# A change to a kernel

A Trainium2 kernel in raw Bass. Each change is traced through the code before it is run; then its result is given, and at the end why.

## The inputs

From the reference program:

~~~python
D_MODEL = 1024
BATCH = 1
SEQ = 512
DEPTH = 2
BRANCH_W = D_MODEL // 2
N_BRANCHES = 3
POOL_WINDOWS = (2, 4, 8, 16)
POOL_GROUPS = 4
POOL_GROUP_W = BRANCH_W // POOL_GROUPS
RET_HEADS = 4
RET_HEAD_DIM = BRANCH_W // RET_HEADS
RET_CHUNK = 128
ROPE_BASE = 10000.0
RWKV_HEAD_DIM = 64
RWKV_HEADS = BRANCH_W // RWKV_HEAD_DIM
RWKV_W_LORA = 64
RWKV_A_LORA = 64
RWKV_SHIFT_W = 3 * BRANCH_W + RWKV_W_LORA + RWKV_A_LORA
IN_SPLIT_SIZES = (BRANCH_W, BRANCH_W, BRANCH_W, BRANCH_W, BRANCH_W, BRANCH_W,
                  RWKV_SHIFT_W, BRANCH_W, N_BRANCHES * D_MODEL)
D_IN = sum(IN_SPLIT_SIZES)
NORM_EPS = 1e-6
RET_NORM_EPS = 1e-5
RWKV_NORM_EPS = 64e-5
D_MIX = D_MODEL
HEAD_DIM = 64
D_SC = D_MIX // 4
D_ATT = D_MIX // 2
D_CC = D_MIX // 4
N_Q_HEADS = D_ATT // HEAD_DIM
N_KV_HEADS = 2
GQA_GROUP = N_Q_HEADS // N_KV_HEADS
SC_WIDTH = 3
CC_WIDTH = 31
WINDOW = 128
BLOCK = 128
ROPE_THETA = 10000.0
D_FF = 2816
LN_EPS = 1e-5
ALPHA = (2.0 * DEPTH) ** 0.25
def setup_inputs(seed=0):
    out = dict(first_inputs(seed))
    for name, value in second_inputs(seed + 1).items():
        if name != "x":
            out[name + "_2"] = value
    return out
def setup_inputs(seed=0):
    import zlib
    import numpy as np
    out = dict(_drawn_inputs(seed))
    spreads = {}
    factors = {'b_ada': 4.332,
     'pool_scale': 3.501,
     'ret_norm_g': 6.714,
     'rwkv_w2': 7.247,
     'rwkv_a0': 7.234,
     'rwkv_k_k': 4.161,
     'rwkv_k_a': 4.036,
     'rwkv_ln_w': 6.194,
     'rwkv_ln_b': 40.415,
     'attn_sink_2': 8.0,
     'cc_conv_b_2': 8.0,
     'cc_ln_g_2': 8.0,
     'cc_ln_b_2': 8.0}
    for name, (base, spread) in spreads.items():
        noise = np.random.default_rng([zlib.crc32(name.encode()), seed]).standard_normal(out[name].shape)
        drawn = base * np.exp(spread * noise) if base else spread * noise
        out[name] = __import__('jax').numpy.asarray(drawn.astype(out[name].dtype))
    for name, factor in factors.items():
        out[name] = (out[name] * factor).astype(out[name].dtype)
    return out
~~~

## The kernel

This version passes the check below. Parts that the changes do not touch are left out, as marked.

~~~python
from contextlib import ExitStack
import itertools
import numpy as np
import concourse.bass as bass
from concourse import mybir
F32 = mybir.dt.float32
FR = mybir.dt.float32r
I32 = mybir.dt.int32
U32 = mybir.dt.uint32
ALU = mybir.AluOpType
ACT = mybir.ActivationFunctionType
AX = mybir.AxisListType
# ... lines 13 to 21 left out
KAPPA = float(np.exp(-0.5))
# ... lines 23 to 27 left out
        self.at = {}
    def add(self, key, name, index, spans):
        self.at[key] = len(self.pieces)
# ... lines 31 to 65 left out
def constants():
    p = np.arange(128)
    i = np.arange(512)
    out = {}
    out["ident"] = np.eye(128, dtype=np.float32)
    out["blk64"] = (p[:, None] // 64 == p[None, :] // 64).astype(np.float32)
    out["mean256"] = np.full((128, 128), 1.0 / 256, np.float32)
    half = 64
    fr = (np.float32(10000.0) ** (-np.arange(half, dtype=np.float32) / half)).astype(np.float32)
    sign = np.where(p < 64, -1.0, 1.0).astype(np.float32)
    out["misc"] = np.stack([fr[p % 64], sign], 1).astype(np.float32)
    lg = np.log1p(-(2.0 ** (-5.0 - np.arange(4))))
    away = 256.0 - (128 * np.arange(4)[None, :, None] + p[:, None, None])
    gv = np.exp(lg[None, None, :] * away)
    ge = 1e-5 * 128.0 * np.exp(2 * lg[None, None, :] * away)
# ... lines 81 to 87 stand in the diff
        second = p % (2 * n) >= n
        lm.append((p[:, None] // (2 * n) == p[second][None, :] // (2 * n)) & ~second[:, None])
    out["lmask"] = np.concatenate(lm, 1).astype(np.uint32)
    out["reset"] = np.broadcast_to((i % 128 != 0).astype(np.float32), (128, 512)).copy()
    cnt = np.stack([1.0 / np.minimum(i[:16] + 1, w) for w in POOLW]).reshape(-1)
    out["invcnt"] = np.broadcast_to(cnt.astype(np.float32), (128, 64)).copy()
    inv = (np.float32(10000.0) ** (-np.arange(32, dtype=np.float32) / 32)).astype(np.float32)
    ang = (i.astype(np.float32)[None, :] * inv[p % 32][:, None]).astype(np.float32).astype(np.float64)
    sg = np.where(p % 64 < 32, -1.0, 1.0)[:, None]
    both = np.stack([np.cos(ang[:64]), np.sin(ang[:64]) * sg[:64]])
    out["rtab"] = both.reshape(2, 64, 4, 128).transpose(3, 2, 0, 1).reshape(128, 512).astype(np.float32)
    j = np.arange(384)[None, :] - 128
    out["amask"] = np.where(np.abs(p[:, None] - j) <= 128, 0.0, -1e30).astype(np.float32)
    return out
def pack_units(units, inputs):
    out = np.empty((len(units), 128, 1024), np.float32)
    for n, (name, index, pieces) in enumerate(units):
# ... lines 105 to 111 left out
        at = 0
# ... lines 113 to 161 left out
def whole(gen, n=8):
    for i, _ in enumerate(gen, 1):
        if i % n == 0:
            yield
def weave(main, side, n):
    for i, _ in enumerate(main, 1):
# ... lines 168 to 171 left out
class Kernel:
# ... lines 173 to 194 left out
    def bank(self, key):
        return self.banks[self.bank_of[key]]
# ... lines 197 to 204 left out
    def memory(self):
# ... lines 206 to 211 left out
        self.ident = a("ident", 128)
# ... lines 213 to 224 left out
        self.G4 = self.alloc(cr, "G4", 2048)
        self.X, self.U, self.Y = (self.alloc(cr, n, 512) for n in ("X", "U", "Y"))
# ... lines 227 to 229 left out
        self.tmp = [a(f"tmp{i}", 512) for i in range(2)]
        self.banks = [ctx.enter_context(nc.psum_tensor(f"bank{i}", [128, 512], F32)) for i in range(8)]
        ca = ExitStack()
        b = lambda n, w, dt=F32, c=ca: self.alloc(c, n, w, dt)
        self.mrg = b("mrg", 4096)
# ... lines 235 to 241 stand in the diff
        cw = ExitStack()
        self.mh, self.ml = b("mh", 4096, FR, cw), b("ml", 4096, FR, cw)
        cw.close()
        self.AR, self.BH, self.VN = b("AR", 4096), b("BH", 2048), b("VN", 2048)
        cw = ExitStack()
# ... lines 247 to 256 left out
        self.vret, self.pt = b("vret", 2048, c=cw), b("pt", 1280, c=cw)
        self.qr, self.kr, self.sw = b("qr", 512, c=cw), b("kr", 512, c=cw), b("sw", 512, c=cw)
        self.onat, self.sgr = self.sw, b("sgr", 512, c=cw)
        self.cosr, self.sinr = b("cosr", 512, c=cw), b("sinr", 512, c=cw)
# ... lines 261 to 265 left out
        self.early = [x for y in (self.mrg, self.AR, self.BH, self.VN, self.KH, self.pt1) for x in
# ... lines 267 to 297 left out
HALF = lambda x, j: x[:, j * 512:(j + 1) * 512]
V4 = lambda x: x[:, :].rearrange("p (h n) -> p h n", h=4)
TIGHT = lambda x, n: x[:, 0:256].rearrange("p (h b n) -> p h b n", h=4, n=n)
FOUR_PART = lambda x, j, n: x[:, :].rearrange("p (h b two n) -> p h b two n", h=4, two=2, n=n)[:, :, :, j, :]
PART = lambda x, j, n: x.rearrange("p (b two n) -> p b two n", two=2, n=n)[:, :, j, :]
TRI = (0, 512, 896, 1152)
SIDE = (337, 321)
LEVELS = tuple(enumerate((2, 4, 8, 16, 32, 64)))
BLOCKS = tuple((nb, kvh, max(nb - 1, 0), min(nb + 2, 4) - max(nb - 1, 0)) for nb in range(4) for kvh in range(2))
class Lane:
# ... lines 308 to 315 left out
    def up(self, *keys):
        self.n += 1
        for key in keys:
            self.k.marks.put(key, self.name, self.n)
        return self.k.sem(self.name), 1
# ... lines 321 to 326 left out
    def wait_ge(self, *keys):
        if self.serial:
            self.reach(self.name, self.n)
        for key in keys:
            self.reach(*self.k.marks.of(key))
# ... lines 332 to 384 left out
    def chunks(self, l):
# ... lines 386 to 390 left out
        self.tail_end(l, 3, 1)
        yield
    def tail_end(self, l, c, g):
        pass
    def beside(self, l, early=0):
        wide = self.wide_conv(l)
        done = 0
        for n, _ in enumerate(self.conv_units(l), 1):
# ... lines 399 to 404 left out
ENGINES = ("pe", "dve", "act", "pool")
ALL = lambda name: tuple((name, e) for e in ENGINES)
class TensorE(Lane):
    serial = False
    def __init__(self, k, e, name):
        super().__init__(k, e, name)
        self.all4, self.ps = Rota([0, 1, 2, 3]), Rota([4, 5, 6, 7])
        self.main2, self.side2 = Rota([0, 1]), Rota([2, 3])
        self.side3, self.adas = Rota([0, 1, 2]), Rota([3])
    def bank(self, rota, key):
        slot = rota.take()
        if slot in self.k.slots:
            self.wait_ge(("free", self.k.slots[slot]))
        self.k.slots[slot] = key
        self.k.bank_of[key] = slot
        return self.k.banks[slot]
# ... lines 421 to 434 left out
    def three(self, out, ah, al, bh, bl, first, last):
        e = self.e
        e.matmul(out, ah, bh, start=first, stop=False, skip_group_check=True)
        e.matmul(out, ah, bl, start=False, stop=False, skip_group_check=True)
        return e.matmul(out, al, bh, start=False, stop=last, skip_group_check=True)
    def turn(self, bank, ins, key):
        for j, x in enumerate(ins):
            t = self.e.transpose(bank[:, j * 128:(j + 1) * 128], x, self.k.ident[:, :])
        return t.then_inc(*self.up(key))
    def gemm(self, keys, name, index, col, xh, xl, ready, rota, nk=8, pieces=None):
        wh, wl, i = self.unit(name, index, pieces or t_pieces(col, 0, nk, len(keys)))
        for g, key in enumerate(keys):
# ... lines 447 to 454 left out
    def halves(self, keys, name, index, pieces, st):
# ... lines 456 to 459 left out
        for hf in range(2):
            for n, (key, wh, wl, i, bank) in enumerate(jobs):
# ... lines 462 to 469 left out
    def tiles(self, keys, name, index, k0s, col, xh, xl, ready, rota, late):
        banks = [self.bank(rota, key) for key in keys]
        nk, held = 2 * len(k0s), []
        for ui, k0 in enumerate(k0s):
# ... lines 474 to 480 left out
            for q, ((u, wh, wl, i), j, t) in enumerate(order):
# ... lines 482 to 493 left out
    def to_hT_tile(self, st, t):
        k = self.k
        self.wait_ge(("x", st, t), ("ident",))
        x = k.xs if st[0] == "A" else k.xn
        for d4 in range(2):
            bank = self.bank(self.ps, ("hT", st, t, d4))
# ... lines 500 to 519 left out
    def turn_x(self, d):
        k = self.k
        bank = self.bank(self.ps, ("xT", d))
        self.wait_ge(*(("x", ("A", 0), t) for t in range(4)), ("ident",))
# ... lines 524 to 538 left out
    def ada(self, l, blocks):
        k = self.k
        for q in blocks:
            bank = self.bank(self.adas, ("ad", l, q))
            for ui in range(4):
                wh, wl, i = self.unit("w_ada", (l,), n_pieces(256 * ui, 512 * q))
                self.wait_ge(("c2",))
                for j in range(2):
                    d = 2 * ui + j
                    c = k.c2[:, 2 * d:2 * d + 2]
                    self.e.matmul(bank[0:2, :], c, HALF(wh, j), start=d == 0, stop=False, skip_group_check=True)
                    t = self.e.matmul(bank[0:2, :], c, HALF(wl, j), start=False, stop=d == 7, skip_group_check=True)
# ... lines 551 to 558 left out
    def rows(self, l):
        k = self.k
        for i in range(4):
            bank = self.bank(self.ps, ("row", l, i))
# ... lines 563 to 567 left out
    def layer_a(self, l, nxt):
# ... lines 569 to 580 left out
        self.at(("ch", l))
# ... lines 582 to 592 left out
    def pool(self, l):
        k = self.k
        for g in range(5):
# ... lines 596 to 599 left out
            if g:
                bank = self.bank(self.ps, ("pd", l, g - 1))
# ... lines 602 to 639 left out
    def retention(self, l):
        k = self.k
        for h in range(5):
# ... lines 643 to 656 left out
            if h < 4:
                yield from self.proj(l, ("rg", l, h), 2560 + h * 128, self.side3)
                for j in range(4):
                    bank = self.bank(self.side3, ("rs", l, h, j))
                    self.wait_ge(("rot", l, h, 0), ("rot", l, h, 1))
                    self.e.matmul(bank[:, 0:512 - 128 * j], k.kr[:, j * 128:(j + 1) * 128], k.qr[:, j * 128:512], start=True,
                                  stop=True).then_inc(*self.up(("rs", l, h, j)))
# ... lines 664 to 666 left out
    def retain(self, l, h):
        k = self.k
        bank = self.bank(self.side3, ("ro", l, h))
        for i in range(4):
            for j in range(i + 1):
                self.wait_ge(("rp", l, h, j), ("rpc", l, h, j), ("rvv", l, j))
                at = TRI[j] + (i - j) * 128
                t = self.e.matmul(bank[:, i * 128:(i + 1) * 128], k.pt[:, at:at + 128], k.vret[:, j * 512 + h * 128:j * 512 + (h + 1) * 128],
                                  start=j == 0, stop=j == i, skip_group_check=True)
        t.then_inc(*self.up(("ro", l, h)))
    def rwkv(self, l):
# ... lines 678 to 682 left out
        for p in range(4):
            bank = self.bank(self.ps, ("ww", l, p))
# ... lines 685 to 692 left out
            bank = self.bank(self.ps, ("wA", l, p))
# ... lines 694 to 703 left out
            bank = self.bank(self.ps, ("wqt", l, p))
            self.wait_ge(("wqb", l, p), ("ident",))
# ... lines 706 to 708 left out
            bank = self.bank(self.ps, ("wvt", l, p))
            self.wait_ge(("wvv", l, p))
            self.turn(bank, [RT[2][:, c * 128:(c + 1) * 128] for c in range(4)], ("wvt", l, p))
    def per_head(self, key, x):
        bank = self.bank(self.ps, key)
        sel = self.k.blk64[:, :].rearrange("p (b n) -> p b n", b=2)[:, :, 0]
        for c in range(4):
            t = self.e.matmul(bank[:, 2 * c:2 * c + 2], x[:, c * 128:(c + 1) * 128], sel, start=True, stop=True,
                              skip_group_check=True)
        t.then_inc(*self.up(key))
    def four(self, bank, lhs, rhs, key):
        for i in range(4):
            t = self.e.matmul(bank[:, i * 64:(i + 1) * 64], lhs(i), rhs(i), start=True, stop=True, skip_group_check=True)
        t.then_inc(*self.up(key))
    def chunk(self, l, c, g):
        k, e = self.k, self.e
        at, last = (l, c, g), (l, c - 1 + g, 1 - g)
# ... lines 726 to 740 stand in the diff
            self.wait_ge(("ident",))
            self.turn(bank, [KB[:, p * 512 + c * 128:p * 512 + (c + 1) * 128] for p in (2 * g, 2 * g + 1)], ("cn", name, at))
        yield
        blk = lambda x: (lambda i: x[:, i * 128:(i + 1) * 128])
        for lv, n in LEVELS:
# ... lines 746 to 754 stand in the diff
            self.wait_ge(("cyy", at, lv))
            self.four(bank, blk(Y), lambda i, n=n: PART(U[:, i * 128:(i + 1) * 128], 1, n), ("cw", at, lv))
            yield
            if lv == 0 and (c or g):
                self.tail(*last)
        S0 = k.SP
        vn = lambda h: k.VN[:, c * 512 + h * 64:c * 512 + (h + 1) * 64]
        def from_state(bank, j):
            self.wait_ge(("cs", at))
            for t in range(2):
                a = k.AR[:, (2 * g + t) * 1024 + j * 512 + c * 128:(2 * g + t) * 1024 + j * 512 + (c + 1) * 128]
# ... lines 766 to 771 stand in the diff
            t = e.matmul(bank[:, i * 64:(i + 1) * 64], G4[:, i * 512 + 256:i * 512 + 384], vn(h), start=c == 0, stop=True,
                         skip_group_check=True)
        t.then_inc(*self.up(("cW", at)))
        yield
        bank = self.bank(self.ps, ("cS", at))
        self.wait_ge(("cWW", at), ("cu", at, 6))
        self.four(bank, blk(U), lambda i: Y[:, i * 64:(i + 1) * 64], ("cS", at))
        yield
        SA = lambda i: Y[:, 256 + i * 64:320 + i * 64]
        if c < 3:
            bank = self.bank(self.ps, ("cK", at))
            self.wait_ge(("cnn", "BN", at), ("cnn", "KN", at), ("cSA", at))
            for i, (h, p, q) in enumerate(heads):
                o = bank[q:q + 64, (p - 2 * g) * 64:(p - 2 * g) * 64 + 64]
                e.matmul(o, k.BN[:, i * 64:(i + 1) * 64], SA(i), start=True, stop=False, skip_group_check=True)
                t = e.matmul(o, k.KN[:, i * 64:(i + 1) * 64], vn(h), start=False, stop=True, skip_group_check=True)
            t.then_inc(*self.up(("cK", at)))
        bank = self.bank(self.ps, ("cY", at))
# ... lines 790 to 792 left out
        for i, (h, p, q) in enumerate(heads):
            o = bank[:, i * 64:(i + 1) * 64]
            e.matmul(o, G4[:, i * 512 + 128:i * 512 + 256], SA(i), start=c == 0, stop=False, skip_group_check=True)
            t = e.matmul(o, G4[:, i * 512 + 384:i * 512 + 512], vn(h), start=False, stop=True, skip_group_check=True)
        t.then_inc(*self.up(("cY", at)))
        yield
    def tail(self, l, c, g):
        k = self.k
        bank = self.bank(self.ps, ("cT", (l, c, g)))
        self.wait_ge(("cyn", (l, c, g)))
        self.turn(bank, [k.YN[:, 0:128], k.YN[:, 128:256], k.X[:, 256:384], k.X[:, 384:512]], ("cT", (l, c, g)))
    def w_out(self, l, nxt):
        k = self.k
        for half in range(2):
            keys = [("wo", l, half, t) for t in range(4)]
            for n, _ in enumerate(self.tiles(keys, "w_out", (l,), [0, 256, 512, 768], 512 * half, k.mh, k.ml,
                                             lambda d: (("mh", l, d), ("ml", l, d)), (self.ps, self.all4)[half], (1, 4)[half])):
# ... lines 810 to 822 left out
    def project(self, name, l, k0s, xh, xl, ready, st, nxt):
        self.at(("pj", st))
        self.mark(("hlast", nxt))
        for half in range(2):
            keys = [("pj", st, half, t) for t in range(4)]
            for n, _ in enumerate(self.tiles(keys, name, (l,), k0s, 512 * half, xh, xl, ready, (self.ps, self.all4)[half],
# ... lines 829 to 833 left out
    def mixer(self, l):
# ... lines 835 to 839 left out
        for t in range(4):
            bank = self.bank(self.all4, ("q", l, t))
            for u, (wh, wl, i) in enumerate(units):
# ... lines 843 to 853 left out
        for t in range(4):
            if t % 2 == 0:
                bank = self.bank(self.main2, ("kv", l, t // 2))
            for u, (wh, wl, i) in enumerate(units):
# ... lines 858 to 874 left out
    def turn_q(self, l, t):
        k = self.k
        bank = self.bank(self.ps, ("qt", l, t))
        self.wait_ge(("qn", l, t))
        self.turn(bank, [k.qn[t % 2][:, n * 128:(n + 1) * 128] for n in range(4)], ("qt", l, t))
    def turn_k(self, l, a):
        k = self.k
        bank = self.bank(self.ps, ("kt", l, a))
# ... lines 883 to 895 left out
    def wide_conv(self, l):
# ... lines 897 to 899 left out
        bank = self.bank(self.ps, ("cm", l))
# ... lines 901 to 905 left out
        bank = self.bank(self.ps, ("cv", l))
# ... lines 907 to 913 left out
        for at in BLOCKS:
# ... lines 915 to 920 left out
    def scores(self, l, nb, kvh, k0, nk):
        k = self.k
        for i in range(4):
            h, q = 4 * kvh + i, 64 * kvh
            bank = self.bank(self.ps, ("as", l, nb, h))
# ... lines 926 to 929 left out
    def values(self, l, nb, kvh, k0, nk):
        k = self.k
        at = (l, nb, kvh)
        n0 = 4 * (2 * nb + kvh)
        out = self.bank(self.main2, ("ao", at))
        def turned(i):
            bank = self.bank(self.ps, ("at", at, i))
            self.wait_ge(("ap", at, i), ("ident",))
# ... lines 938 to 942 left out
        for i in range(4):
# ... lines 944 to 946 left out
            for j in range(nk):
                t = self.e.matmul(out[:, h * 64:(h + 1) * 64], pT[:, j * 128:(j + 1) * 128],
                                  k.v2[:, (k0 + j) * 128 + kvh * 64:(k0 + j) * 128 + kvh * 64 + 64], start=j == 0,
                                  stop=j == nk - 1, skip_group_check=True)
# ... lines 951 to 954 left out
        if kvh:
            bank = self.bank(self.ps, ("aot", l, nb))
            self.wait_ge(("aon", l, nb, 1))
            self.turn(bank, [k.ao[:, i * 128:(i + 1) * 128] for i in range(4)], ("aot", l, nb))
class VectorE(Lane):
    at_steps = (2, 6)
    def tt(self, o, a, b, op):
        return self.e.tensor_tensor(o, a, b, op)
# ... lines 963 to 976 left out
    def program(self):
# ... lines 978 to 981 left out
        c2 = k.c2[:, :].rearrange("p (d two) -> p d two", two=2)
# ... lines 983 to 1005 left out
    def angles(self):
        k = self.k
        pos, turns = HALF(k.mrg, 7), k.sgr[:, :]
        self.wait_ge(("pos",))
        self.e.tensor_copy(pos, HALF(k.mrg, 6).bitcast(I32)).then_inc(*self.up())
        yield
        self.wait_ge(("misc",))
        self.ts(pos, pos, k.misc[:, 0:1], None, ALU.mult).then_inc(*self.up())
        yield
        big = 12582912.0
        c1 = 6.28125
        c2 = float(np.float32(2 * np.pi - c1))
# ... lines 1018 to 1024 stand in the diff
            self.wait_ge()
            self.ts(turns, turns, big, None, ALU.add).then_inc(*self.up())
            self.wait_ge()
            self.ts(turns, turns, big, None, ALU.subtract).then_inc(*self.up())
            yield
            self.wait_ge()
            self.stt(ang, turns, -c1, pos, ALU.mult, ALU.add).then_inc(*self.up())
            yield
            self.wait_ge()
            self.stt(ang, turns, -c2, ang, ALU.mult, ALU.add).then_inc(*self.up())
            yield
            self.wait_ge()
            self.stt(ang, turns, -c3, ang, ALU.mult, ALU.add).then_inc(*self.up())
            yield
            self.wait_ge()
            self.ts(ang, ang, float(off * 2 * np.pi), pi, ALU.add, ALU.min).then_inc(*self.up())
            self.wait_ge()
            self.ts(ang, ang, -pi, None, ALU.max).then_inc(*self.up(("ang", i)))
# ... lines 1043 to 1050 left out
    def first(self):
# ... lines 1052 to 1055 left out
        two = lambda x, d: x.rearrange("p (a b) -> p a b", a=2)[:, :, d:d + 1]
        low = lambda d: self.lower(HALF(k.hl, d), k.RT[d][:, :], HALF(k.hh, d), [("hd", d), ("vd", d)], [("ld", d)])
        for d in range(8):
# ... lines 1059 to 1062 left out
            self.tt(two(mod[:, 0:16], d), two(mod[:, 0:16], d), two(k.cols[:, ba:ba + 16], d), ALU.add).then_inc(*self.up())
# ... lines 1064 to 1088 left out
    def rows(self, l):
        k = self.k
        for i in range(4):
            c = 16 + 4 * i if i < 2 else 4 * i - 8
            self.wait_ge(("ident",), *([("row", l, i - 2)] if i > 1 else []))
            self.tt(V4(k.tmp[i % 2]), k.ident[:, :].unsqueeze(1).broadcast_to([128, 4, 128]),
                    k.mod[l][:, c:c + 4].unsqueeze(2).broadcast_to([128, 4, 128]), ALU.mult).then_inc(*self.up(("dg", l, i)))
            yield
    def modulate(self, st, t):
# ... lines 1098 to 1100 left out
        self.stt(xs, k.x_tile(t), k.stat[:, 4 + t:5 + t], k.KH[:, 0:1024], ALU.mult, ALU.mult).then_inc(*self.up())
        self.wait_ge(("rowc", st[1], 3))
        self.tt(xs, xs, k.KH[:, 1024:2048], ALU.add).then_inc(*self.up(("x", st, t)))
    def layer_a(self, l, nxt):
# ... lines 1105 to 1115 left out
        self.at(("ch", l))
# ... lines 1117 to 1164 left out
    def branch(self, l, n, gates):
        k = self.k
        for m2 in range(4):
            for m in (2 * m2, 2 * m2 + 1):
                if m >= gates:
                    yield from self.gate_unit(l, n, m)
            yield from self.steps()
            for m in (2 * m2, 2 * m2 + 1):
# ... lines 1173 to 1179 stand in the diff
                    self.wait_ge()
                    self.tt(acc, acc, s, ALU.add).then_inc(*self.up(("bt", l, n, m)))
                if n == 2 and m:
                    self.lower(HALF(k.ml, m - 1), HALF(k.mrg, m - 1), HALF(k.mh, m - 1), [("mh", l, m - 1)], [("ml", l, m - 1)])
        if n == 2:
            self.lower(HALF(k.ml, 7), HALF(k.mrg, 7), HALF(k.mh, 7), [("mh", l, 7)], [("ml", l, 7)])
# ... lines 1186 to 1195 left out
    def rope(self, l, h, j):
# ... lines 1197 to 1200 left out
        bank = k.bank(key)
        self.wait_ge(key, *((("rot", l, 0), ("rot", l, 1)) if l else (("sin", 0),)), *ALL(("ch", l)),
                     *([("rs", l, h - 1, 3)] if h else []))
        self.tt(dst, bank[:, :], k.cosr[:, :], ALU.mult).then_inc(*self.up())
        self.tt(sw[0:64, :], bank[64:128, :], k.sinr[64:128, :], ALU.mult).then_inc(*self.up())
        self.tt(sw[64:128, :], bank[0:64, :], k.sinr[0:64, :], ALU.mult).then_inc(*self.up(("free", key)))
        self.wait_ge()
        self.tt(dst, dst, sw, ALU.add).then_inc(*self.up(("rot", l, h, j)))
    def retained(self, l):
# ... lines 1210 to 1212 left out
        for t in range(4):
            key = ("rv", l, t)
            self.wait_ge(key, ("gam",), *ALL(("ch", l)))
            self.tt(V4(HALF(k.vret, t)), V4(k.bank(key)), k.gam[:, 4 * t:4 * t + 4].unsqueeze(2).broadcast_to([128, 4, 128]),
                    ALU.mult).then_inc(*self.up(("rvv", l, t), ("free", key)))
    def retention(self, l):
        k = self.k
        if l == 0:
            drain(self.spare)
            self.wait_ge(("sin", 1))
            self.ts(k.sinr[:, :], k.sinr[:, :], k.misc[:, 1:2], -1.0, ALU.mult, ALU.mult).then_inc(*self.up(("tab",)))
        for h in range(5):
# ... lines 1225 to 1237 left out
                self.lower(HALF(k.ol, h - 1), k.sgr[:, :], HALF(k.oh, h - 1), [("oh", l, 1, h - 1)], [("ol", l, 1, h - 1)])
            if h < 4:
                yield from self.steps()
                self.wait_ge(("rgs", l, h))
                self.tt(k.sgr[:, :], k.bank(("rg", l, h))[:, :], k.sgr[:, :], ALU.mult).then_inc(
# ... lines 1243 to 1249 stand in the diff
        self.at(("rd", l))
    def spread(self, l, h):
        st, ob = self.k.stat, self.k.bank(("ro", l, h))
        for i in range(4):
            self.wait_ge(("ro", l, h))
# ... lines 1255 to 1271 left out
    def rwkv(self, l):
# ... lines 1273 to 1276 left out
        for p in range(4):
# ... lines 1278 to 1290 left out
            self.tt(c4, c4, e4[:, 12:16].unsqueeze(2).broadcast_to([128, 4, 128]), ALU.subtract).then_inc(*self.up())
# ... lines 1292 to 1301 left out
            AR = k.AR[:, p * 1024:(p + 1) * 1024]
            self.wait_ge(("wE", l, p))
            self.tt(AR[:, 512:1024], r, E1, ALU.mult).then_inc(*self.up())
# ... lines 1305 to 1320 left out
            self.tt(HALF(k.KH, p), kt, E2, ALU.mult).then_inc(*self.up())
# ... lines 1322 to 1331 left out
            self.e.tensor_copy(q.rearrange("p (h n) -> p h n", h=8), k.nq[:, :].unsqueeze(2).broadcast_to([128, 8, 64])).then_inc(
# ... lines 1333 to 1340 left out
            self.stt(AR[:, 0:512], kk, -1.0, E3, ALU.mult, ALU.mult).then_inc(*self.up(("wE3", l, p)))
# ... lines 1342 to 1344 left out
            self.tt(HALF(k.BH, p), kk, E2, ALU.mult).then_inc(*self.up())
# ... lines 1346 to 1354 left out
    def rwkv_out(self, l):
        k = self.k
        for p in range(4):
            y = HALF(k.KH, p)
            self.wait_ge(("cyo", (l, 3, p // 2)), ("ogz", l, p))
            self.tt(y, y, HALF(k.ogs, p), ALU.mult).then_inc(*self.up(("oy", l, p)))
            if p:
                self.lower(HALF(k.ol, p - 1), HALF(k.KH, p - 1), HALF(k.oh, p - 1), [("oh", l, 2, p - 1)], [("ol", l, 2, p - 1)])
        self.lower(HALF(k.ol, 3), HALF(k.KH, 3), HALF(k.oh, 3), [("oh", l, 2, 3)], [("ol", l, 2, 3)])
    def chunk(self, l, c, g):
# ... lines 1365 to 1388 stand in the diff
            self.wait_ge(("cw", at, lv), ("lmask",))
            if n < 32:
                m = (k.lmask[:, lv * 64:(lv + 1) * 64].rearrange("p (b n) -> p b n", n=n)
                     .unsqueeze(1).broadcast_to([128, 4, nb, n]))
                e.copy_predicated(FOUR_PART(U, 1, n), m, TIGHT(wb, n)).then_inc(
                    *self.up(("cu", at, lv + 1), ("free", ("cw", at, lv))))
            else:
                for b in range(nb):
                    s = 2 * n * b
                    self.wait_ge()
# ... lines 1399 to 1407 stand in the diff
        spt = k.SP[:, :].rearrange("p (t j v) -> p t j v", t=2, j=2)
        if c == g == 0:
            self.wait_ge()
            e.memset(k.SP[:, :], 0.0).then_inc(*self.up())
        for j in range(2) if c else ():
            q = slice(64 * j, 64 * j + 64)
            self.wait_ge()
            self.tt(spt[q, :, j, :], st[q, :, :], bc(0)[q, :, :], ALU.mult).then_inc(*self.up(*([("cs", at)] if j else [])))
# ... lines 1416 to 1430 left out
        y4, n4, q4 = v4(k.bank(("cY", at))), v4(k.YN), v4(k.X)
        hs = k.hs
        self.wait_ge(("cY", at))
# ... lines 1434 to 1436 left out
        self.wait_ge(*([("cT", last)] if c or g else []))
        self.tt(n4, y4, hs[:, 0:4].unsqueeze(2).broadcast_to([128, 4, 64]), ALU.subtract).then_inc(*self.up(("free", ("cY", at))))
# ... lines 1439 to 1444 left out
        self.tt(k.X[:, 256:512].rearrange("p (h n) -> p h n", h=4), vn,
                k.bon[:, c * 8 + 4 * g:c * 8 + 4 * g + 4].unsqueeze(2).broadcast_to([128, 4, 64]), ALU.mult).then_inc(*self.up())
        yield
    def tail(self, l, c, g):
        k = self.k
        n4 = V4(k.YN)
        self.wait_ge(("crs", (l, c, g)))
        self.tt(n4, n4, k.hs[:, 8:12].unsqueeze(2).broadcast_to([128, 4, 64]), ALU.mult).then_inc(*self.up(("cyn", (l, c, g))))
    def tail_end(self, l, c, g):
        k = self.k
        key = ("cT", (l, c, g))
        y = k.KH[:, 2 * g * 512:(2 * g + 2) * 512].rearrange("p (t n) -> p t n", t=2)[:, :, c * 128:(c + 1) * 128]
        self.wait_ge(("ckh", (l, c, g)))
        self.tt(y, y, k.bank(key)[:, 256:512].rearrange("p (t n) -> p t n", t=2), ALU.add).then_inc(
            *self.up(("cyo", (l, c, g)), ("free", key)))
# ... lines 1460 to 1578 left out
    def mixer(self, l):
# ... lines 1580 to 1582 left out
        self.wait_ge(*ALL(st))
# ... lines 1584 to 1604 left out
    def turned_by(self, o, tm, x, cs, sn):
        two = lambda y, j: y.rearrange("p a h (two n) -> p a h two n", two=2)[:, :, :, j, :]
        self.tt(o, x, cs, ALU.mult).then_inc(*self.up())
        for j in range(2):
            self.wait_ge()
            self.tt(two(tm, j), two(x, 1 - j), two(sn, j), ALU.mult).then_inc(*self.up())
        self.wait_ge()
    def rope_q(self, l, t):
        k = self.k
        heads = lambda y: y[:, :].rearrange("p (a h n) -> p a h n", a=1, h=8)
        tab = lambda j: k.rtab[:, 128 * t + 64 * j:128 * t + 64 * j + 64].rearrange("p (a h n) -> p a h n", a=1, h=1).broadcast_to(
            [128, 1, 8, 64])
        o, x = heads(k.qn[t % 2]), heads(k.bank(("q", l, t)))
        self.wait_ge(("q", l, t), ("rtab", l), *([("qt", l, t - 2)] if t > 1 else []))
        self.turned_by(o, heads(k.qs), x, tab(0), tab(1))
        self.tt(o, o, heads(k.qs), ALU.add).then_inc(*self.up(("qn", l, t), ("free", ("q", l, t))))
    def rope_k(self, l, a):
        k = self.k
        heads = lambda y: y.rearrange("p (t h n) -> p t h n", t=2, h=2)
        tab = lambda j: k.rtab[:, 256 * a:256 * a + 256].rearrange("p (t c h n) -> p t c h n", t=2, c=2, h=1)[:, :, j, :, :].broadcast_to(
            [128, 2, 2, 64])
        o, tm = heads(k.kn[a][:, :]), heads(k.qs[:, 0:256])
# ... lines 1627 to 1690 left out
        for at in BLOCKS:
# ... lines 1692 to 1722 left out
    def values(self, l, nb, kvh, k0, nk):
        k = self.k
        at = (l, nb, kvh)
# ... lines 1726 to 1730 left out
        self.tt(k.ao[:, o].rearrange("p (h n) -> p h n", h=4), k.bank(("ao", at))[:, o].rearrange("p (h n) -> p h n", h=4),
                s[:, 16:20].unsqueeze(2).broadcast_to([128, 4, 64]), ALU.mult).then_inc(
# ... lines 1733 to 1738 left out
class ScalarE(Lane):
    at_steps = (0, 4)
    def act(self, o, a, f, bias=0.0, scale=1.0, **kw):
        return self.e.activation(o, a, f, bias=bias, scale=scale, **kw)
# ... lines 1743 to 1746 left out
    def program(self):
# ... lines 1748 to 1752 left out
        self.e.copy(k.c2[:, :].rearrange("p (d two) -> p d two", two=2)[:, :, 0], k.cact[:, 0:8]).then_inc(*self.up(("c2h",)))
# ... lines 1754 to 1796 left out
    def rows(self, l):
        k = self.k
        for i in range(4):
            key = ("row", l, i)
            self.wait_ge(key, *([("ol", l - 1, 2, 3)] if l else []))
            self.e.copy(HALF(k.KH, i), k.bank(key)[:, :]).then_inc(*self.up(("rowc", l, i), ("free", key)))
            yield
    def layer_a(self, l, nxt):
# ... lines 1805 to 1814 left out
        self.at(("ch", l))
# ... lines 1816 to 1826 left out
    def gate_unit(self, l, n, m):
# ... lines 1828 to 1830 left out
        if n == 2:
            self.wait_ge(key, *ALL(("rd", l)))
# ... lines 1833 to 1836 left out
        self.act(o, k.bank(key)[:, :], ACT.Sigmoid).then_inc(*self.up(("bs", l, n, m), ("free", key)))
# ... lines 1838 to 1856 left out
    def branch(self, l, n, gates):
        k = self.k
        for m2 in range(4):
# ... lines 1860 to 1863 left out
            if n == 2:
                for m in (2 * m2, 2 * m2 + 1):
                    self.wait_ge(("bt", l, 2, m), ("cY", (l, 3, 1)))
                    self.e.copy(HALF(k.mh, m), HALF(k.mrg, m)).then_inc(*self.up(("mh", l, m)))
    def last_gates(self, l):
        for m in range(8):
            yield from self.gate_unit(l, 2, m)
    def out_gates(self, l):
        k = self.k
        for p in range(4):
            yield from self.steps()
            key = ("og", l, p)
# ... lines 1876 to 1881 stand in the diff
        k = self.k
        for h in range(5):
            yield from self.steps() if h < 4 else self.gate_unit(l, 1, 0)
            yield from self.steps() if h < 4 else self.gate_unit(l, 1, 1)
            if h:
                self.wait_ge(("ry", l, h - 1), *ALL(("ch", l)))
                self.e.copy(HALF(k.oh, h - 1), k.sgr[:, :]).then_inc(*self.up(("oh", l, 1, h - 1)))
            if h < 4:
                yield from self.steps()
                key = ("rg", l, h)
                self.wait_ge(key, *ALL(("ch", l)), *([("ol", l, 1, h - 1)] if h else []))
                self.act(k.sgr[:, :], k.bank(key)[:, :], ACT.Sigmoid).then_inc(*self.up(("rgs", l, h)))
                for j in range(4):
                    if j < 3:
                        key = ("rs", l, h, j)
                        n = 512 - 128 * j
                        self.wait_ge(key, ("rp", l, h, j))
                        self.e.copy(k.pt[:, TRI[j] + 128:TRI[j] + n], k.bank(key)[:, 128:n]).then_inc(
# ... lines 1900 to 1905 left out
    def shifted(self, key, mu, before):
        k = self.k
        self.wait_ge(key, *before)
        self.act(k.PP[:, 1:513], k.bank(key)[:, :], ACT.Identity, scale=mu).then_inc(*self.up(("ppc", key)))
    def rwkv(self, l):
# ... lines 1911 to 1916 left out
        last = ("wa", l)
        for p in range(4):
# ... lines 1919 to 1937 left out
            self.shifted(("wr", l, p), mu("mu_r"), [("pp", last)])
# ... lines 1939 to 1952 left out
            last = ("wv", l, p)
            for _ in range(5):
                yield
            key = ("wvt", l, p)
            vn = k.VN[:, :].rearrange("p (c q n) -> p c q n", c=4, q=4)[:, :, p, :]
# ... lines 1958 to 1970 stand in the diff
            self.wait_ge(("oy", l, p), ("by", l, 1, 7))
            self.e.copy(HALF(k.oh, p), HALF(k.KH, p)).then_inc(*self.up(("oh", l, 2, p)))
    def chunk(self, l, c, g):
        k = self.k
        at, last = (l, c, g), (l, c - 1 + g, 1 - g)
        X, Y = k.X, k.Y
        before = [("cY", last), ("cvar", last)] if c or g else ALL(("ch", l))
        yield
        for name, o in (("BN", k.BN), ("KN", k.KN)):
            key = ("cn", name, at)
            self.wait_ge(key, *before)
            self.e.copy(o[:, :], k.bank(key)[:, 0:256]).then_inc(*self.up(("cnn", name, at), ("free", key)))
        yield
        for lv, n in LEVELS:
            key = ("ct", at, lv)
            self.wait_ge(key, *before)
            self.e.copy(TIGHT(X, n), FOUR_PART(k.bank(key), 0, n)).then_inc(*self.up(("cx", at, lv), ("free", key)))
            yield
            key = ("cy", at, lv)
            self.wait_ge(key, ("cz", l))
            self.e.copy(FOUR_PART(Y, 0, n), TIGHT(k.bank(key), n)).then_inc(*self.up(("cyy", at, lv), ("free", key)))
            yield
            yield
            if lv == 0 and (c or g):
                self.tail(*last)
# ... lines 1996 to 2004 left out
    def tail(self, l, c, g):
        k = self.k
        key = ("cT", (l, c, g))
        for j in range(2):
            p = 2 * g + j
            self.wait_ge(key)
            self.act(k.KH[:, p * 512 + c * 128:p * 512 + (c + 1) * 128], k.bank(key)[:, j * 128:(j + 1) * 128], ACT.Identity,
# ... lines 2012 to 2045 left out
    def ffn(self, l, name, nxt):
# ... lines 2047 to 2050 left out
        for m in range(NFF):
# ... lines 2052 to 2058 left out
            self.wait_ge(key, *([("fl", st, m - 2)] if m > 1 else ALL(st)))
# ... lines 2060 to 2077 left out
    def mixer(self, l):
# ... lines 2079 to 2081 left out
        self.wait_ge(*ALL(st))
# ... lines 2083 to 2166 left out
        for at in BLOCKS:
# ... lines 2168 to 2177 left out
        at = (l, nb, kvh)
# ... lines 2179 to 2187 left out
    def values(self, l, nb, kvh, k0, nk):
        k = self.k
        at = (l, nb, kvh)
        n0 = 4 * (2 * nb + kvh)
        def turned(i):
            g, u = divmod(n0 + i - 3, 4)
            before = [("av", (l, g // 2, g % 2), u)] if g >= 0 else []
            self.wait_ge(("at", at, i), *before)
# ... lines 2196 to 2210 left out
class Pool(Lane):
# ... lines 2212 to 2222 left out
    def program(self):
# ... lines 2224 to 2228 left out
        self.load(k.gmask[:, :], A["gmask"], ("gmask",))
# ... lines 2230 to 2242 left out
    def layer_a(self, l, nxt):
# ... lines 2244 to 2259 left out
        self.wait_ge(*ALL(("ch", l)))
# ... lines 2261 to 2269 left out
        self.wait_ge(*ALL(("out", l)))
# ... lines 2271 to 2274 left out
        if l == DEPTH - 1:
            self.wait_ge(*ALL(("wo", l)))
# ... lines 2277 to 2296 left out
    def retention(self, l):
        k, st = self.k, self.k.stat
        for h in range(5):
            yield from self.steps(8)
            if h == l == 0:
                self.wait_ge(("sin", 0), ("tab",))
# ... lines 2303 to 2323 left out
    def rows(self, st, l, ln):
        k, A = self.k, self.k.A
        self.at(("pj", st))
        self.wait_ge(*ALL(("pj", st)))
# ... lines 2328 to 2337 left out
    def mixer(self, l):
# ... lines 2339 to 2341 left out
        self.wait_ge(*ALL(st))
# ... lines 2343 to 2346 left out
        for x, at, n in ((k.ccp, 0, 15), (k.ccp, 527, 32), (k.ccp, 1071, 17), (k.scp, 0, 1), (k.scp, 513, 32), (k.scp, 1057, 31)):
# ... lines 2348 to 2367 left out
        at, m = (1 + 2 * d, 2) if k.plan is not None else (0, 1)
# ... lines 2369 to 2428 left out
        at = 0
# ... lines 2430 to 2450 left out
~~~

## The check

Each version is built for the chip and then run in the instruction-level simulator with its race detector on. The run must end, and the outputs must be finite and agree with the reference within bounds. A version can fail by a data race, a semaphore race, a deadlock, NaN or inf, wrong values, a read of memory that it has not written, or a refusal by the build. The simulator fills memory that was never written with NaN and refuses most reads of bytes that still belong to an earlier tile. The race detector takes semaphore waits and drains, with what follows from them, as order. Queue order serves between TensorE's matmuls and transposes, except in the row-tile case below; on another engine it does not order a compute instruction's write after an earlier compute instruction's read, whatever the distance. It also counts as data races, when nothing orders them, two engines on one PSUM bank and 32-partition quadrant, reads included; two matmuls from different row tiles of one tiling mode into one bank and quadrant; and two Pool instructions in which different Q7 cores both read or both write the same 16 partitions, the cores being counted from each operand's start partition. A wait on an engine's compute instruction covers its earlier compute instructions. Most reads of SBUF or PSUM bytes last written under another tensor's name are refused, padding included.

## Change 1, to the kernel above

~~~diff
--- before.py
+++ after.py
@@ -81,7 +81,7 @@
     out["decay"] = np.concatenate([gv.reshape(128, 16), ge.transpose(0, 2, 1).reshape(128, 16)], 1).astype(np.float32)
     s, t = p[:, None], p[None, :]
     strict, incl = (s < t), (s <= t)
-    out["gmask"] = np.concatenate([strict, incl], 1).astype(np.float32)
+    out["gmask"] = np.concatenate([incl, strict, incl], 1).astype(np.float32)
     out["m1"] = ((s // 2 == t // 2) & (s < t)).astype(np.float32)
     lm = []
     for n in (2, 4, 8, 16):
@@ -235,7 +235,7 @@
         self.gate = b("gate", 1024)
         self.ones = b("ones", 128)
         self.gam, self.wcnt, self.bon = b("gam", 32), b("wcnt", 64), b("bon", 32)
-        self.gmask, self.m1, self.lmask = b("gmask", 256), b("m1", 128), b("lmask", 256, U32)
+        self.gmask, self.m1, self.lmask = b("gmask", 384), b("m1", 128), b("lmask", 256, U32)
         self.em, self.st, self.hs = b("em", 64), b("st", 256), b("hs", 12)
         self.SP, self.YN = b("SP", 256), b("YN", 256)
         self.KH = b("KH", 2048)
@@ -726,15 +726,15 @@
         cs = slice(c * 128, (c + 1) * 128)
         G4, X, U, Y = k.G4, k.X, k.U, k.Y
         heads = [(4 * g + i, (4 * g + i) // 2, 64 * (i % 2)) for i in range(4)]
+        part = lambda x, p, q, j: x[q:q + 64, (2 * p + j) * 512 + c * 128:(2 * p + j) * 512 + (c + 1) * 128]
+        both = lambda p, q: k.AR[q:q + 64, p * 1024:(p + 1) * 1024].rearrange("p (two n) -> p two n", two=2)[:, :, cs]
+        left = lambda KB, p, q: KB[q:q + 64, p * 512 + c * 128:p * 512 + (c + 1) * 128]
+        bank = self.bank(self.ps, ("cg", at))
+        self.wait_ge(*ALL(("ch", l)))
         for i, (h, p, q) in enumerate(heads):
-            bank = self.bank(self.ps, ("cg", at, i))
-            self.wait_ge(*ALL(("ch", l)))
-            ar = k.AR[q:q + 64, p * 1024:(p + 1) * 1024].rearrange("p (two n) -> p two n", two=2)[:, :, cs]
-            for j, KB in enumerate((k.BH, k.KH)):
-                o = bank[:, 256 * j:256 * j + 256].rearrange("p (two n) -> p two n", two=2)
-                t = e.matmul(o, KB[q:q + 64, p * 512 + c * 128:p * 512 + (c + 1) * 128], ar, start=True, stop=True,
-                             skip_group_check=True)
-            t.then_inc(*self.up(("cg", at, i)))
+            t = e.matmul(bank[:, i * 128:(i + 1) * 128], left(k.BH, p, q), part(k.AR, p, q, 0), start=True, stop=True,
+                         skip_group_check=True)
+        t.then_inc(*self.up(("cg", at)))
         yield
         for KB, name in ((k.BH, "BN"), (k.KH, "KN")):
             bank = self.bank(self.ps, ("cn", name, at))
@@ -746,9 +746,15 @@
             bank = self.bank(self.ps, ("ct", at, lv))
             self.wait_ge(("cu", at, lv))
             self.turn(bank, [U[:, i * 128:(i + 1) * 128] for i in range(4)], ("ct", at, lv))
+            if 0 < lv < 5:
+                h, p, q = heads[lv - 1]
+                bank = self.bank(self.ps, ("ck", at, lv))
+                e.matmul(bank[:, 0:128], left(k.BH, p, q), part(k.AR, p, q, 1), start=True, stop=True, skip_group_check=True)
+                e.matmul(bank[:, 128:384].rearrange("p (two n) -> p two n", two=2), left(k.KH, p, q), both(p, q), start=True, stop=True,
+                         skip_group_check=True).then_inc(*self.up(("ck", at, lv)))
             yield
             bank = self.bank(self.ps, ("cy", at, lv))
-            self.wait_ge(("cx", at, lv))
+            self.wait_ge(("cx", at, lv), ("cG0", at))
             self.four(bank, lambda i: G4[:, i * 512:i * 512 + 128], lambda i: X[:, i * 64:(i + 1) * 64], ("cy", at, lv))
             yield
             bank = self.bank(self.ps, ("cw", at, lv))
@@ -766,6 +772,7 @@
                 e.matmul(bank[:, t * 128:(t + 1) * 128], a, S0[:, t * 128:(t + 1) * 128], start=t == 0, stop=False,
                          skip_group_check=True)
         bank = self.bank(self.ps, ("cW", at))
+        self.wait_ge(("cG", at))
         if c:
             from_state(bank, 0)
         for i, (h, p, q) in enumerate(heads):
@@ -1018,7 +1025,7 @@
         c3 = float(2 * np.pi - c1 - float(np.float32(c2)))
         pi = 3.1415925
         for i, off in enumerate((0.25, 0.0)):
-            ang = HALF(k.mrg, 6) if i else k.cosr[:, :]
+            ang = (k.cosr, k.sinr)[i][:, :]
             self.wait_ge()
             self.ts(turns, pos, float(1 / (2 * np.pi)), off, ALU.mult, ALU.add).then_inc(*self.up())
             yield
@@ -1173,7 +1180,7 @@
                 s = HALF(k.sg2, m) if n == 2 else k.tmp[m % 2][:, :]
                 acc = HALF(k.mrg, m)
                 y = ("by", l, n, m)
-                self.wait_ge(y, ("bs", l, n, m), *([("sin", 1)] if l == n == 0 and m > 5 else []))
+                self.wait_ge(y, ("bs", l, n, m))
                 self.tt(acc if n == 0 else s, s, k.bank(y)[:, :], ALU.mult).then_inc(
                     *self.up(("free", y), *([("bt", l, n, m)] if n == 0 else [])))
                 if n:
@@ -1243,7 +1250,7 @@
                     *self.up(("rgz", l, h), ("free", ("rg", l, h))))
                 for j in range(4):
                     self.wait_ge(("rs", l, h, j), ("gmask",), *([("ro", l, h - 1)] if h else []))
-                    self.tt(k.pt[:, TRI[j]:TRI[j] + 128], k.bank(("rs", l, h, j))[:, 0:128], k.gmask[:, 128:256],
+                    self.tt(k.pt[:, TRI[j]:TRI[j] + 128], k.bank(("rs", l, h, j))[:, 0:128], k.gmask[:, 0:128],
                             ALU.mult).then_inc(*self.up(("rp", l, h, j), *([("free", ("rs", l, h, 3))] if j == 3 else [])))
                     yield
             yield
@@ -1365,24 +1372,26 @@
         k, e = self.k, self.e
         at, last = (l, c, g), (l, c - 1 + g, 1 - g)
         G4, U = k.G4, k.U
-        before = [("cY", last)] if c or g else ALL(("ch", l))
-        for i in range(4):
-            self.wait_ge(("cg", at, i), ("gmask",), *before)
-            self.tt(HALF(G4, i).rearrange("p (two n) -> p two n", two=2),
-                    k.bank(("cg", at, i))[:, :].rearrange("p (two n) -> p two n", two=2),
-                    k.gmask[:, :].unsqueeze(1).broadcast_to([128, 2, 256]), ALU.mult).then_inc(
-                *self.up(("cgm", at, i), ("free", ("cg", at, i))))
-        yield
-        ga = G4[:, :].rearrange("p (h n) -> p h n", h=4)[:, :, 0:128]
-        self.wait_ge(("m1",))
-        self.tt(V4(U), ga, k.m1[:, :].unsqueeze(1).broadcast_to([128, 4, 128]), ALU.mult).then_inc(*self.up())
+        bank = k.bank(("cg", at))
+        over = lambda x: x.unsqueeze(1).broadcast_to([128, 4, 128])
+        self.wait_ge(("cg", at), ("gmask",), ("m1",), *([] if c or g else ALL(("ch", l))))
+        self.tt(V4(U), V4(bank), over(k.m1[:, :]), ALU.mult).then_inc(*self.up())
         self.wait_ge(("ident",))
-        self.tt(V4(U), V4(U), k.ident[:, :].unsqueeze(1).broadcast_to([128, 4, 128]), ALU.add).then_inc(*self.up(("cu", at, 0)))
+        self.tt(V4(U), V4(U), over(k.ident[:, :]), ALU.add).then_inc(*self.up(("cu", at, 0)))
+        self.tt(V4(G4)[:, :, 0:128], V4(bank), over(k.gmask[:, 128:256]), ALU.mult).then_inc(*self.up(("cG0", at), ("free", ("cg", at))))
+        yield
         yield
         if c or g:
             self.tail(*last)
         for lv, n in LEVELS:
             yield
+            if lv == 1 and (c or g):
+                self.tail_end(*last)
+            if 0 < lv < 5:
+                i = lv - 1
+                self.wait_ge(("ck", at, lv))
+                self.tt(G4[:, i * 512 + 128:i * 512 + 512], k.bank(("ck", at, lv))[:, 0:384], k.gmask[:, :], ALU.mult).then_inc(
+                    *self.up(("free", ("ck", at, lv)), *([("cG", at)] if i == 3 else [])))
             yield
             nb = 64 // n
             wb = k.bank(("cw", at, lv))
@@ -1399,9 +1408,6 @@
                     e.tensor_copy(V4(U)[s:s + n, :, s + n:s + 2 * n], TIGHT(wb, n)[s:s + n, :, b, :]).then_inc(
                         *self.up(*([("cu", at, lv + 1), ("free", ("cw", at, lv))] if b == nb - 1 else [])))
             yield
-            if c or g:
-                if lv == 1:
-                    self.tail_end(*last)
         em = k.em[:, 32 * g:32 * g + 32].rearrange("p (t j c) -> p t j c", t=2, j=4)
         bc = lambda j: em[:, :, j, c].unsqueeze(2).broadcast_to([128, 2, 64])
         st = k.st[:, g * 128:(g + 1) * 128].rearrange("p (t v) -> p t v", t=2)
@@ -1876,6 +1882,8 @@
             self.wait_ge(key, *ALL(("rd", l)))
             self.act(HALF(k.ogs, p), k.bank(key)[:, :], ACT.Sigmoid).then_inc(*self.up(("ogs", l, p)))
     def retained(self, l):
+        if l == 0:
+            self.sines(l)
         for _ in range(4):
             yield from self.steps()
     def retention(self, l):
@@ -1958,13 +1966,11 @@
             self.wait_ge(key)
             self.e.copy(vn, k.bank(key)[:, :].rearrange("p (c n) -> p c n", c=4)).then_inc(*self.up(("wvn", l, p), ("free", key)))
             self.wait_ge(("wbc", l, p))
-        if l == 0:
-            self.sines(l)
     def sines(self, l):
         k = self.k
-        for i, (o, x) in enumerate(((k.cosr[:, :], k.cosr[:, :]), (k.sinr[:, :], HALF(k.mrg, 6)))):
+        for i, x in enumerate((k.cosr[:, :], k.sinr[:, :])):
             self.wait_ge(("ang", i))
-            self.act(o, x, ACT.Sin).then_inc(*self.up(("sin", i)))
+            self.act(x, x, ACT.Sin).then_inc(*self.up(("sin", i)))
     def rwkv_out(self, l):
         k = self.k
         for p in range(4):
~~~

### Trace

1. The hunks, in order.
- `constants`: `gmask` becomes `[incl, strict, incl]`, 384 columns.
- `memory`: `gmask` tile 256 to 384 floats.
- TensorE `chunk`: the four banks `("cg", at, i)` become one bank `("cg", at)` with four matmuls of BH against AR part 0, columns `i*128`.
- TensorE levels: new bank `("ck", at, lv)` for lv 1 to 4 with two matmuls; `cy` also waits `("cG0", at)`.
- TensorE `cW`: waits `("cG", at)`.
- VectorE `angles`: the second angle goes to `k.sinr`, not `HALF(k.mrg, 6)`.
- VectorE `branch`: the `("sin", 1)` wait is dropped.
- VectorE `retention`: mask slice `128:256` becomes `0:128`.
- VectorE `chunk`: U built from the bank; G4 written in five pieces; the `("cY", last)` wait is gone; `tail_end` moves earlier.
- ScalarE: `sines` moves from `rwkv` to `retained`, now in place.

2. Masks. Old columns per head of G4: BH·AR0 strict, BH·AR1 incl, KH·AR0 strict, KH·AR1 incl. New: `V4(G4)[:, :, 0:128]` takes `gmask[:, 128:256]`, which is strict. Columns 128:512 take `ck` columns 0:384, which hold BH·AR1, KH·AR0, KH·AR1, times incl, strict, incl. The layout agrees. Retention's `gmask[:, 0:128]` is incl, as old `128:256` was. Does U lose the strict mask? `m1` contains `(s < t)`, so bank·m1 equals bank·strict·m1. The load `k.gmask[:, :]` from `A["gmask"]` follows the tile width; the declaration of `A` is left out. Growth is 512 bytes a partition.

3. The new `cg` loop, run for g = 0. `heads` gives (h, p, q) = (0,0,0), (1,0,64), (2,1,0), (3,1,64).
- i = 0: `left` is `BH[0:64, c*128:...]`, `part` is `AR[0:64, ...]`, out `bank[:, 0:128]`.
- i = 1: `BH[64:128, ...]`, `AR[64:128, ...]`, out `bank[:, 128:256]`.
- i = 2: partitions 0:64, out `bank[:, 256:384]`.
- i = 3: partitions 64:128, out `bank[:, 384:512]`.
Each matmul has K = 64, M = 128, N = 128, so all four share one tiling mode and write all four quadrants of the same bank.

4. Which row tile does each use? The Trainium skill, "TensorE: Matmul & The Clock Gate", states that the tile's row position comes from the SBUF start partition of `lhsT` and `rhs`. So i = 0 and 2 are row tile 0, i = 1 and 3 row tile 64. Is anything between them? The waits, the one on `free` in `self.bank` and `self.wait_ge(*ALL(("ch", l)))`, stand before the loop; `TensorE` has `serial = False`; the only increment is `t.then_inc(*self.up(("cg", at)))` after the loop. Old code took `self.bank(self.ps, ("cg", at, i))` inside the loop, one bank per head from the rota 4, 5, 6, 7, so both matmuls of a bank had the same q. The Trainium skill, "PSUM — Partial Sum Buffer", states that different row tiles must not access one bank at once, that software has to synchronise them, and that disjoint columns do not help. The check excludes row tiles from queue order and names this pair as a race. Finding: matmuls i = 0 and i = 1 at `at = (0, 0, 0)` are an unordered pair in one bank and quadrant, on every schedule.

5. `start=True` four times in that bank: each clears the written-bits and overwrites its own columns; none accumulates, so values alone would hold.

6. The `ck` bank. lv = 1 uses `heads[0]`, lv = 4 uses `heads[3]`. Both matmuls of one bank use the same q, hence one row tile, and the output 128:384 stays inside 512 columns. The read waits `("ck", at, lv)` and gives `("free", ("ck", at, lv))`. Closed by `h, p, q = heads[lv - 1]`.

7. Rota `ps` per level now takes ct, ck, cy, cw: four slots, so each bank waits for the free of the same kind one level back for lv 2 to 4. `ct` and `cy` are freed by ScalarE, `ck` and `cw` by VectorE in level order. At lv 1, the lv 0 sequence ct, cy, cw, cT is followed by ct, ck, cy, cw; so `cw` of lv 1 reuses the `cT` slot, freed in `tail_end`. Moving `tail_end` ahead of VectorE's `("cw", at, 1)` wait is what avoids a cycle, and it waits `("ckh", ...)` from ScalarE's `tail` after lv 0. No cycle among these lines.

8. The removed wait `("cY", last)`. G4 is read by the `cY` matmuls of the previous step. Does VectorE overwrite G4 early? VectorE's own `chunk` of the previous step holds `self.wait_ge(("cY", at))`, which comes before the next `chunk` on that lane; that wait orders the G4 and U writes. At c = g = 0 `ALL(("ch", l))` is kept.

9. Neighbours on VectorE. The U add follows `wait_ge(("ident",))`, which on a serial lane waits for the multiply. The G4 write follows without a wait, but touches G4 and reads the bank and `gmask` only; its increment covers the earlier bank read before `free`. `cy` waits `cG0` for columns 0:128; `cW` waits `cG`, given at i = 3, covering all four writes, and `cY` follows it on TensorE.

10. The sines. `angles` now writes `k.sinr`, allocated in a `cw` scope like `cosr`, which `angles` already wrote; `turns` is `k.sgr`. Whether `sinr` overlaps bytes that `rwkv` or `chunk` use depends on lines 247 to 256 and 261 to 265, left out. `pos` is `HALF(k.mrg, 7)`, read by VectorE until the last angle; `branch` writes `acc` there on the same engine, and without `("sin", 1)` the order rests on the serial self-wait in `wait_ge(y, ("bs", l, n, m))`, provided `angles` is drained first. In-place Sin waits `("ang", i)`; the sign multiply waits `("sin", 1)`. When `retained` runs relative to `angles` is left out, so a wait cycle can be neither shown nor excluded. `rope` waits `ALL(("ch", l))`, so retention follows the chunks.

11. Weighing. The row-tile pair of step 4 is certain and sits in the first `chunk` of layer 0, before retention uses the sines. The matters of step 10 are only possible and rest on unprinted lines. The build is expected to accept the operands, and the run is expected to stop at the race detector on bank `("cg", (0, 0, 0))`.

Verdict before the run: it fails with a data race (chance of passing: 6 in 100).

### Result

The version failed with a data race.

~~~text
PsumBankConflict: PSUM bank conflict (core 0): PE WRITE(bank4) and the earlier PE WRITE(bank4) both use PSUM bank 4, partitions 0-31, and nothing orders them: the earlier instruction is PE instruction #901 and engine PE is only synchronized with PE instructions through #900. PSUM collision: two Tensor Engine matmuls from different row tiles (stationary operands at SBUF partitions 0 and 64, tiling mode 64x128) write the same PSUM bank quadrant (partitions 0-127 and 0-127) without ordering. The PE array runs different row tiles of one tiling mode concurrently; on trn2 this is NRT error 1004 (PSUM_COLLISION) at 4 or more fp32 columns per matmul and silently wrong sums at 1-2 columns.
Prior Instruction I-1047 :  PE Matmult wait:S[pool]>=14 out=[dt.float32@bank4_set:[[512, 128], [1, 128]]] in=[dt.float32@AR_set:[[4096, 64], [1, 128]], dt.float32@BH_set:[[2048, 64], [1, 128]]] start_tensor_calc=True stop_tensor_calc=True tile_size=(64, 128) tile_position=(0, 0) 
Current Instruction I-1048 :  PE Matmult out=[dt.float32@bank4_set+128:[[512, 128], [1, 128]]] in=[dt.float32@AR_set+262144:[[4096, 64], [1, 128]], dt.float32@BH_set+131072:[[2048, 64], [1, 128]]] start_tensor_calc=True stop_tensor_calc=True tile_size=(64, 128) tile_position=(64, 0) 
~~~

## Trying a fix

Step 4 found this fault. I-1047 and I-1048 are its heads i = 0 and 1: stationary BH at partitions 0 and 64, columns 0 and 128 of bank4. A repair must order the second row tile after the first while keeping the one bank that `V4(bank)` reads.

~~~diff
--- before.py
+++ after.py
@@ -732,8 +732,12 @@
         bank = self.bank(self.ps, ("cg", at))
         self.wait_ge(*ALL(("ch", l)))
-        for i, (h, p, q) in enumerate(heads):
-            t = e.matmul(bank[:, i * 128:(i + 1) * 128], left(k.BH, p, q), part(k.AR, p, q, 0), start=True, stop=True,
-                         skip_group_check=True)
-        t.then_inc(*self.up(("cg", at)))
+        for r in range(2):
+            if r:
+                self.wait_ge(("cgr", at))
+            for i in (r, r + 2):
+                h, p, q = heads[i]
+                t = e.matmul(bank[:, i * 128:(i + 1) * 128], left(k.BH, p, q), part(k.AR, p, q, 0), start=True, stop=True,
+                             skip_group_check=True)
+            t.then_inc(*self.up(("cg" if r else "cgr", at)))
         yield
         for KB, name in ((k.BH, "BN"), (k.KH, "KN")):
~~~

Heads 0 and 2 share row tile 0, heads 1 and 3 row tile 64. The wait on `cgr` orders the second pair after both writes of the first, so the bank never sees both tiles at once. It adds one increment per chunk step and no bank or SBUF. The risk is that the left-out `reach` drops a wait on its own lane, or that the moved `sinr` angle or the `ck` rota hides a second fault. Chance of passing: 82 in 100.

The patched version passed the check.

The patched version passed but was not run on a chip. The run confirms that the `cgr` wait orders the row tiles and that no second fault showed. The patch cures the fault, giving up the overlap between the two pairs. The cause's "A repair must order" is too strong: a bank per row tile would also satisfy the rule. The forecast's doubt about `reach` rested on left-out lines. The sine and `ck` hunks were not tested alone.

## Why change 1 failed

The deciding rule stands in the message and in the Trainium skill, "PSUM — Partial Sum Buffer": different row tiles must not use one bank at once, and software has to keep them apart. The passing kernel took one bank per head, so each bank's matmuls shared `q`.

A chip would meet this fault too: that page reports error 1004 from four fp32 columns per matmul, and these write 128 (not run on a chip).

The trace in hindsight. Step 4 decided it, from the operands listed in step 3. One inference in step 10 is false: the first `chunk` also waits `ALL(("ch", l))`, so that mark comes before the chunks, and the same wait in `rope` does not put retention after them; the words "before retention uses the sines" in step 11 lose that support. The verdict does not rest on it. Steps 2 and 10 rested on left-out lines: the declaration of `A`, the placement of `sinr`, the time of `retained`. The patched version leaves those lines alone and passes, so in the simulator the sine move, the dropped `("sin", 1)` wait and the dropped `("cY", last)` wait brought no failure. It also keeps the single `cg` bank, so the rota of step 7 ran to the end without the deadlock that step ruled out.

To carry over. When matmuls that had a PSUM bank each are packed into one bank, list the SBUF start partition of each matmul's operands. Where these put the matmuls on different row tiles of one tiling mode and both write one bank and 32-partition quadrant, they need separate banks or quadrants, operands on one row tile, or an order between them, such as a semaphore wait; disjoint columns and TensorE queue order do not separate them.
